# A change to a kernel

A Trainium2 kernel in raw Bass. Each change is traced through the code before it is run; then its result is given, and at the end why.

## The inputs

From the reference program:

~~~python
D_MODEL = 2048
BATCH = 1
SEQ = 256
DEPTH = 1
CHUNK = 64
EPS = 1e-6
S5_GROUPS = 32
S5_GROUP_DIM = 16
S5_WIDTH = S5_GROUPS * S5_GROUP_DIM
S5_STATE = 64
S5_DT_MIN = 1e-3
S5_DT_MAX = 1e-1
HG_HEADS = 6
HG_DK = 128
HG_DV = 128
HG_KEY_WIDTH = HG_HEADS * HG_DK
HG_WIDTH = HG_HEADS * HG_DV
ML_HEADS = 4
ML_DH = 192
ML_WIDTH = ML_HEADS * ML_DH
ML_CONV = 4
MIX_WIDTH = S5_WIDTH + HG_WIDTH + ML_WIDTH
N_BRANCH = 3
FFN_DIM = 5632
FFN_CONV = 3
IN_WIDTHS = (S5_WIDTH,
             HG_KEY_WIDTH, HG_KEY_WIDTH,
             HG_WIDTH, HG_WIDTH,
             ML_WIDTH, ML_WIDTH, ML_WIDTH,
             ML_HEADS, ML_HEADS,
             N_BRANCH * D_MODEL)
IN_TOTAL = 12040
_first_inputs = first_inputs
_narrow_inputs = first_inputs
Q_BLOCK = 128
D_PLE = 256
POOL_WIDTH = D_MODEL // 2
POOL_WINDOWS = (2, 4, 8, 16)
POOL_GROUPS = len(POOL_WINDOWS)
POOL_GROUP_WIDTH = POOL_WIDTH // POOL_GROUPS
V_HEAD = 128
MLA_HEADS = (D_MODEL // 2) // V_HEAD
QK_NOPE = 128
def setup_inputs(seed=0):
    out = dict(first_inputs(seed))
    for name, value in second_inputs(seed + 1).items():
        if name != "x":
            out[name + "_2"] = value
    return out
def setup_inputs(seed=0):
    import zlib
    import numpy as np
    out = dict(_drawn_inputs(seed))
    spreads = {}
    factors = {'mix_norm_gain_2': 8.0,
     'pool_scale_2': 7.062,
     'q_lat_gain_2': 8.0,
     'kv_lat_gain_2': 8.0,
     'w_uq_2': 4.839,
     'w_ukv_2': 3.541,
     'q_norm_gain_2': 8.0,
     'k_norm_gain_2': 8.0,
     'ffn_norm_gain_2': 8.0,
     'expert_u_2': 2.759,
     'ple_norm_gain_2': 64.0,
     'p_2': 3.546,
     'w_ple_gate_2': 5.296,
     'w_ple_proj_2': 3.546}
    for name, (base, spread) in spreads.items():
        noise = np.random.default_rng([zlib.crc32(name.encode()), seed]).standard_normal(out[name].shape)
        drawn = base * np.exp(spread * noise) if base else spread * noise
        out[name] = __import__('jax').numpy.asarray(drawn.astype(out[name].dtype))
    for name, factor in factors.items():
        out[name] = (out[name] * factor).astype(out[name].dtype)
    return out
~~~

## The kernel

This version passes the check below. Parts that the changes do not touch are left out, as marked.

~~~python
from contextlib import ExitStack
import numpy as np
import concourse.bass as bass
from concourse import mybir
F32 = mybir.dt.float32
F32R = mybir.dt.float32r
I32 = mybir.dt.int32
U32 = mybir.dt.uint32
ALU = mybir.AluOpType
ACT = mybir.ActivationFunctionType
AX = mybir.AxisListType
P = 128
T = 256
D = 2048
KD = D // P
EPS = 1e-6
SLOTS = 2
# ... lines 18 to 33 left out
PANELS = {}
# ... lines 35 to 40 left out
    PANELS[_name] = _n
    _n += _k
NPANELS = _n
def _runs():
    names, runs = list(PANELS) + [None], []
    for a, b in zip(names, names[1:]):
        first, end, split = PANELS[a], NPANELS if b is None else PANELS[b], a in SPLIT
# ... lines 48 to 55 left out
SPLIT = ("wout", "up", "down", "in2", "wout2", "pq", "eu", "ev", "pg")
# ... lines 57 to 63 left out
XQ = {name: 4 * k for k, name in enumerate(("merged", "ffn", "mix2", "y", "ffn2", "ple"))}
# ... lines 65 to 74 left out
CC = {}
# ... lines 76 to 89 left out
OUT = {}
# ... lines 91 to 93 left out
    OUT[_name] = _n
# ... lines 95 to 102 left out
class Count:
    def __init__(self, eng, sem):
        self.eng, self.sem, self.base, self.i, self.per, self.k = eng, sem, 0, None, 0, 0
    def value(self):
        return self.base + self.k if self.i is None else self.i * self.per + (self.base + self.k)
    def mark(self, ins):
        ins.then_inc(self.sem, 1)
        self.k += 1
    def link(self, ins):
        self.mark(ins)
        self.eng.wait_ge(self.sem, self.value())
    def enter(self, i, per):
        self.base, self.k, self.i, self.per = self.base + self.k, 0, i, per
    def leave(self, times):
        assert self.k == self.per, (self.k, self.per)
        self.base, self.k, self.i = self.base + times * self.per, 0, None
def two_blocks_kernel(nc, xT, stream, params, consts, mixc, pT, pos, outT):
    ctx = ExitStack()
    with ctx:
        def sem(name):
            return ctx.enter_context(nc.semaphore(name))
# ... lines 124 to 130 left out
        with nc.sbuf_tensor("hn1", [P, D * 2], F32) as hn1, nc.sbuf_tensor("spare1", [P, 4096], F32), \
                nc.sbuf_tensor("arena1", [P, ARENA1], F32) as arena1:
            pass
        with nc.sbuf_tensor("below_mixcon", [P, 8192 + 95 * T], F32), nc.sbuf_tensor("mixcon", [P, NMIX], F32) as mixcon:
            pass
        whi, wlo = (sb(name, [P, D], F32R) for name in ("whi", "wlo"))
        with nc.sbuf_tensor("parked", [P, 8192], F32) as parked:
            res2 = parked[:, 2 * T:2 * T + KD * T]
            pTs = parked[:, 28 * T:30 * T]
        xhi, xlo = (sb(name, [P, KD * T], F32R) for name in ("xhi", "xlo"))
        with nc.sbuf_tensor("arena3", [P, ARENA2 + KD * T], F32) as arena3:
            pass
        arena2 = sb("arena2", [P, ARENA2])
        res = sb("res", [P, KD * T])
        thi = [xhi[:, k * T:(k + 1) * T] for k in range(2)]
        tlo = [xlo[:, (14 + k) * T:(15 + k) * T] for k in range(2)]
        ps = ctx.enter_context(nc.psum_tensor("ps", [P, 8, BANK], F32))
# ... lines 148 to 156 left out
        def nx(n=KD):
            return area2(12288, n * T)
# ... lines 159 to 166 left out
        z2, y2 = area2(0, 17 * T), area2(W1 - 4096, KD * T)
# ... lines 168 to 175 left out
        ident, ones, iota = (con[:, CC[c]:CC[c] + P] for c in ("ident", "ones", "iota"))
        ZU, ZQ, ZF, ZI, ZG, ZC, ZV, ZO, ZIF, ZGA, ZGB = 0, 4, 10, 16, 22, 28, 34, 40, 46, 47, 63
# ... lines 178 to 198 left out
        merged = area(24 * T, KD * T)
# ... lines 200 to 203 left out
        qn, kn, qrope, krope, rq, sq, vtm = (area2(at2 + k * 2048, 2048) for k in range(7))
# ... lines 205 to 234 left out
        x_in, par_in, con_in, mix_in, pos_in, p_in, out_st = (sem(s) for s in (
            "x_in", "par_in", "con_in", "mix_in", "pos_in", "p_in", "out_st"))
        landed = [sem(f"landed{s}") for s in range(2 * SLOTS)]
# ... lines 238 to 244 stand in the diff
        evac_done = sem("evac_done")
        rms_sq, rms_ss, rms_ms, rms_rt, rms_out = (sem(s) for s in (
            "rms_sq", "rms_ss", "rms_ms", "rms_rt", "rms_out"))
        dve_step, act_step, pool_step = sem("dve_step"), sem("act_step"), sem("pool_step")
        S = {k: sem(k) for k in (
# ... lines 250 to 256 left out
            "ff_silu", "ff_out", "res_done",
# ... lines 258 to 263 left out
        def turn(i, per, v):
            return v if i is None else i * per + v
        def wait_landed(eng, n, half, i=None, per=0):
            eng.wait_ge(landed[2 * (n % SLOTS) + half], turn(i, 16 * per // SLOTS, 16 * (n // SLOTS + 1)))
        def high_parts(act, n, i=None, per=0):
            s, before = split_index(n), split_before(n)
            for g in range(4):
                if g % 2 == 0:
                    wait_landed(act, n, g // 2, i, per)
                if before is not None and g < 3:
                    act.wait_ge(quarter_used, turn(i, 3 * per, 3 * (s - 1) + g + 1))
                elif before is not None:
                    act.wait_ge(panel_done, turn(i, per, before + 1))
                act.activation(quarters(whi, g), quarters(ring[:, n % SLOTS, :], g), ACT.Copy).then_inc(w_hi, 1)
        def rests(eng, n, i=None, per=0):
            first, done = (0, w_lo_pool) if eng is nc.gpsimd else (1, w_lo_dve)
            for g in (first, first + 2):
                eng.wait_ge(w_hi, turn(i, 4 * per, 4 * split_index(n) + g + 1))
                eng.tensor_tensor(quarters(wlo, g), quarters(ring[:, n % SLOTS, :], g), quarters(whi, g).bitcast(F32),
                                  ALU.subtract).then_inc(done, 1)
        def rests_loop(eng, n, count):
            turns = count // 4 if count >= 8 else 0
            if turns:
                with eng.Fori(0, turns) as i:
                    for j in range(4):
                        rests(eng, n + j, i, 4)
            for j in range(4 * turns, count):
                rests(eng, n + j)
# ... lines 292 to 302 stand in the diff
            def fill(n, half=None, i=None):
                src = stream[n] if i is None else stream[bass.ds(i * 2 + n, 1)].rearrange("a p n -> p (a n)")
                for b in (0, 1) if half is None else (half,):
                    c = slice(b * D // 2, (b + 1) * D // 2)
                    sp.dma_start(ring[:, n % SLOTS, c], src[:, c]).then_inc(landed[2 * (n % SLOTS) + b], 16)
            def refill(n, split, i=None):
                if not split:
                    sp.wait_ge(panel_done, turn(i, 2, n - 1))
                    fill(n, None, i)
                    return
                for b in range(2):
                    v = turn(i, 4, 2 * split_index(n - 2) + b + 1)
# ... lines 315 to 319 left out
            sp.dma_start(res[:], xT).then_inc(x_in, 16)
# ... lines 321 to 323 left out
            for first, end, split in RUNS:
                first, end = first + SLOTS, min(end + SLOTS, NPANELS)
                turns = (end - first) // 2 if end - first >= 4 else 0
                if turns:
                    with sp.Fori(0, turns) as i:
                        for n in range(first, first + 2):
                            refill(n, split, i)
                for n in range(first + 2 * turns, end):
                    refill(n, split)
            for q in range(4):
                sp.wait_ge(S["out_ready"], 4 * q + 4)
                sp.dma_start(outT[:, q * 4 * T:(q + 1) * 4 * T], res[:, q * 4 * T:(q + 1) * 4 * T]).then_inc(out_st, 16)
# ... lines 336 to 338 left out
        def _(pe):
            def arrive(n, i=None, per=0):
                for half in range(2):
# ... lines 342 to 354 stand in the diff
            def quarter_ready(n, g, i=None, per=0):
                pe.wait_ge((w_lo_pool, w_lo_dve)[g % 2], turn(i, 2 * per, 2 * split_index(n) + g // 2 + 1))
            def products(out, k, hi, lo, start, stop, **kw):
                b = slice(k * P, (k + 1) * P)
                pe.matmul(out, whi[:, b], hi, start=start, stop=False, **kw)
                pe.matmul(out, whi[:, b], lo, start=False, stop=False, **kw)
                return pe.matmul(out, wlo[:, b], hi, start=False, stop=stop, **kw)
            def project_split(n, p, name, i=None):
                pe.wait_ge(evac_done, turn(i, 4, p - 3))
# ... lines 364 to 370 stand in the diff
                    mm.then_inc(quarter_used if g < 3 else panel_done, 1)
            def split_loop(n, p, count, name=None):
                if name:
                    project_split(n, p, name)
                done = 1 if name else 0
                turns = (count - done) // 4
                with pe.Fori(0, turns) as i:
                    for j in range(done, done + 4):
# ... lines 379 to 389 stand in the diff
                            project(n + j, p + j, src, i, 4, 4)
# ... lines 391 to 402 stand in the diff
                    for g in range(4):
                        quarter_ready(n + k, g, i, 4)
                        for m in range(4 * g, 4 * g + 4):
                            mm = products(ps[:, m // 2, (m % 2) * T:(m % 2 + 1) * T], m, thi[k % 2], tlo[k % 2],
                                          first and m % 2 == 0, end, skip_group_check=True)
                        mm.then_inc(quarter_used if g < 3 else panel_done, 1)
                one(0, first=True)
                turns = (count - 2) // 4
                with pe.Fori(0, turns) as i:
                    for k in range(1, 5):
                        one(k, i)
                for k in range(1 + 4 * turns, count):
# ... lines 415 to 422 stand in the diff
            def s5_inputs(g):
                pe.wait_ge(evac_done, g + 1)
                if g:
                    pe.wait_ge(S["s5_pre"], g)
                for j in range(4):
                    rows = slice(32 * j, 32 * j + 32)
# ... lines 429 to 448 left out
            for m in range(4):
                for k in range(4):
                    mm = pe.matmul(ps[:, 4 + m, 0:T], slot(n, 4 * m + k), yt(k), start=(k == 0), stop=(k == 3))
                mm.then_inc(S["s5_glu"] if m < 3 else panel_done, 1)
            def hg_values(h):
                if h == 0:
                    pe.wait_ge(evac_done, ZG)
# ... lines 456 to 516 left out
            pe.sem_inc(panel_done, 2)
# ... lines 518 to 567 left out
            def merge(m, i=None):
                n = PANELS["merge"] + 2 * m
                project(n, OUT["gc"] + m, hn1, i, 8, 4)
# ... lines 571 to 573 left out
                if m >= 2:
                    pe.wait_ge(S["branch_read"], m - 1 if i is None else i * 4 + (m - 1))
# ... lines 576 to 578 left out
                                   yt(k), start=k in (0, 4, 10), stop=k in (3, 9, 15), skip_group_check=True)
                mm.then_inc(panel_done, 1)
            for m in range(4):
                merge(m)
# ... lines 583 to 595 stand in the diff
            arrive(n)
            pe.wait_ge(S["po_d"], 1)
            for c in range(8):
# ... lines 599 to 603 left out
                mm.then_inc(S["po_y"] if c < 7 else panel_done, 1)
            pe.wait_ge(S["po_yc"], 8)
            sum_squares(4, sq, 4)
            sum_squares(5, sq[:, 4 * T:8 * T], 4, 5)
            pe.wait_ge(rms_out, 24)
            o = 0
            def small(n, blocks, src, m=P, width=P, last=False):
# ... lines 611 to 619 left out
                if last:
                    pe.wait_ge(S["at_q"], o)
                    pe.sem_inc(panel_done, 1)
# ... lines 623 to 631 left out
            for c in range(2):
# ... lines 633 to 643 left out
                pe.sem_inc(panel_done, 1)
# ... lines 645 to 664 left out
            def at_scores(h):
# ... lines 666 to 669 left out
                bank = ps[:, 4 + u, :]
# ... lines 671 to 689 left out
                          skip_group_check=True).then_inc(S["at_o"], 1)
            at_scores(0)
            for h in range(AH):
# ... lines 693 to 700 stand in the diff
            for b in range(2):
                if b:
                    pe.wait_ge(S["pk_sc"], 4)
                for c in range(16):
                    if c % 4 == 0 and b == 0:
                        pe.wait_ge(evac_done, OUT["eu"])
# ... lines 707 to 710 left out
            mm.then_inc(panel_done, 1)
            split_loop(PANELS["eu"], OUT["eu"], NK // 2)
# ... lines 713 to 719 left out
            def token(t, i=None):
                v = (lambda c: c if i is None else i * 16 + c)
                pe.wait_ge(S["oh1_done"], v(t + 1))
                if t % 4 < 2:
                    pe.wait_ge(S["oh2_done"], turn(i, 8, t // 4 * 2 + t % 4 + 1))
                else:
                    pe.wait_ge(S["oh2_act"], turn(i, 4, t // 4 + 1))
                if t % 4 == 0 and t >= 16:
                    pe.wait_ge(S["tok_ev"], t // 4 - 3 if i is None else i * 4 + (t // 4 - 3))
# ... lines 729 to 738 left out
            pe.wait_ge(S["res_done"], 16)
            pe.wait_ge(p_in, 16)
            for half in range(2):
# ... lines 742 to 750 left out
                mm.then_inc(panel_done, 1)
# ... lines 752 to 754 left out
        def _(dve):
# ... lines 756 to 770 left out
            def normalise(r, src, dst, gain, tiles, bank=4):
                dve.wait_ge(rms_ss, r + 1)
                rms_c["ms"].link(ts(rstd[:], ps[:, bank, 0:T], 1.0 / (tiles * P), EPS, ALU.mult, ALU.add))
                dve.wait_ge(rms_rt, r + 1)
                L(dve.reciprocal(rstd[:], rstd[:]))
                for k in range(tiles):
                    c = slice(k * T, (k + 1) * T)
                    last = stt(dst[:, c], src[:, c], pc(gain, k), rstd[:], ALU.mult, ALU.mult)
                    if (k + 1) % (tiles // 4) == 0:
                        rms_c["out"].link(last)
                    else:
                        step.mark(last)
# ... lines 783 to 796 left out
            def evac_add(p, j, i=None):
                n = panel_of(p)
                rests(dve, n + 1, i, 4)
                dve.wait_ge(panel_done, turn(i, 4, n + 1))
# ... lines 801 to 937 left out
            for k in range(6):
                x, w = zt(ZC + k), mca[:, k * T:(k + 1) * T]
                dve.wait_ge(evac_done, ZC + k + 1)
# ... lines 941 to 947 left out
            dve.wait_ge(evac_done, ZIF + 1)
# ... lines 949 to 994 left out
            def merge(m, i=None):
                v = (lambda c, per: c if i is None else i * per + c)
                gate = (lambda k: zt(k + m) if i is None else z[:, bass.ds(i * (4 * T) + (k + m) * T, T)])
                out = merged[:, m * T:(m + 1) * T] if i is None else merged[:, bass.ds(i * (4 * T) + m * T, T)]
                a, b = ps[:, 4 + 2 * (m % 2), 0:T], ps[:, 4 + 2 * (m % 2), T:2 * T]
                dve.wait_ge(panel_done, v(PANELS["merge"] + 2 * m + 2, 8))
                L(tt(mg[0], a, gate(ZGA), ALU.mult))
                L(tt(mg[1], b, gate(ZGB), ALU.mult))
                dve.wait_ge(evac_done, v(OUT["gc"] + m + 1, 4))
# ... lines 1004 to 1008 left out
            with dve.Fori(0, 3) as i:
                cs = (step, N["branch_read"], N["merged_done"])
                for c, per in zip(cs, (12, 4, 4)):
                    c.enter(i, per)
                for m in range(4, 8):
# ... lines 1014 to 1024 stand in the diff
                    p = OUT["up"] + 2 * u + half
                    rests(dve, PANELS["up"] + 2 * u + half + 1, i, 4)
                    w = (lambda c: par[:, bass.ds(i * 16 + (COL["fconv"] + 8 * u + 4 * half + c), 1)])
                    x = ps[:, p % 4, 0:T]
                    dve.wait_ge(panel_done, i * 4 + (PANELS["up"] + 2 * u + half + 1))
                    L(ts(f, x, w(2), w(3), ALU.mult, ALU.add))
                    L(stt(f[:, 1:T], x[:, 0:T - 1], w(1), f[:, 1:T], ALU.mult, ALU.add))
                    evac.link(stt(f[:, 2:T], x[:, 0:T - 2], w(0), f[:, 2:T], ALU.mult, ALU.add))
                dve.wait_ge(S["ff_silu"], i * 2 + (u + 1))
                tell("ff_out", tt(gff[:, bass.ds(i * (2 * T) + u * T, T)], fa, fb, ALU.mult))
            with dve.Fori(0, FT // 2) as i:
                for c, per in ((step, 8), (evac, 4), (N["ff_out"], 2)):
                    c.enter(i, per)
                for u in range(2):
                    ffn_pair(u, i)
                for c in (step, evac, N["ff_out"]):
                    c.leave(FT // 2)
            def add_all(n, src):
                dve.wait_ge(panel_done, n)
# ... lines 1044 to 1047 left out
            def tile_rest(k, src, before, i=None):
                dve.wait_ge(tile_hi, turn(i, 4, before + k + 1))
                c = src[:, k * T:(k + 1) * T] if i is None else src[:, bass.ds(i * (4 * T) + k * T, T)]
                tile_c.mark(tt(tlo[k % 2], c, thi[k % 2].bitcast(F32), ALU.subtract))
            def accumulation_rests(n, count, src, before):
                tile_rest(0, src, before)
                turns = (count - 1) // 4
                with dve.Fori(0, turns) as i:
                    tile_c.enter(i, 4)
# ... lines 1057 to 1059 left out
                    tile_c.leave(turns)
                for k in range(1 + 4 * turns, count):
                    tile_rest(k, src, before)
                    rests(dve, n + k)
# ... lines 1064 to 1071 stand in the diff
            for k in range(4):
                dst, d, a = pb[k % 2], 1 << k, 2 * k
                s3 = src[:, a * T:8 * T].rearrange("p (c t) -> p c t", t=T)
                d3 = dst[:, a * T:8 * T].rearrange("p (c t) -> p c t", t=T)
# ... lines 1076 to 1078 left out
                c = slice(a * T, (a + 2) * T)
                cnt = mc("invcnt", T, k * T).unsqueeze(1).to_broadcast([P, 2, T])
                L(tt(pb[2][:, c].rearrange("p (c t) -> p c t", t=T), dst[:, c].rearrange("p (c t) -> p c t", t=T), cnt, ALU.mult))
                rests(dve, PANELS["in2"] + 10 + 2 * k)
                last = tt(pb[2][:, c], pb[2][:, c], z2[:, c], ALU.subtract)
# ... lines 1084 to 1088 left out
            for c in range(8):
                if c < 7:
                    dve.wait_ge(S["po_y"], c + 1)
                else:
                    dve.wait_ge(panel_done, PANELS["pool"] + 1)
# ... lines 1094 to 1104 left out
            for o in range(28):
                dve.wait_ge(S["at_q"], o + 1)
                bank = ps[:, 4 + o % 4, :]
# ... lines 1108 to 1119 left out
            for r in range(2):
# ... lines 1121 to 1132 left out
                else:
                    L(stt(kn, kn, pc("kn_n"), rq, ALU.mult, ALU.mult))
                    tell("at_qn", ts(kro, z2t(16)[0:64, :], par[0:64, COL["kn_r"]:COL["kn_r"] + 1], None, ALU.mult))
                    dve.wait_ge(S["at_rot"], 2)
                    L(tt(ang, ps[0:64, 4, 0:T], sin, ALU.mult))
                    L(tt(kro, kro, cos, ALU.mult))
# ... lines 1139 to 1144 stand in the diff
                dve.wait_ge(S["at_s"], h + 1)
                if h >= 2:
                    dve.wait_ge(S["at_t"], h - 1)
# ... lines 1148 to 1154 left out
                tell("at_p", ts(sc[u][:, P:384], sc[u][:, P:384], k[:, 7:8], None, ALU.mult))
                if h:
                    dve.wait_ge(S["at_o"], h)
# ... lines 1158 to 1167 stand in the diff
                L(dve.max(vals[:, 0:8], src))
                L(dve.max_index(idx[:, 0:8], vals[:, 0:8], src))
                L(dve.match_replace(src, vals[:, 0:8], src, -3e38))
# ... lines 1171 to 1226 left out
            def rows(g, i=None):
                if g:
                    dve.wait_ge(S["tok_mm"], 4 * g if i is None else i * 16 + 4 * g)
# ... lines 1230 to 1235 left out
            dve.wait_ge(evac_done, OUT["pg"])
# ... lines 1237 to 1240 left out
            with dve.Fori(0, T // 16 - 1) as i:
                N["oh1_done"].enter(i, 16)
                N["tok_ev"].enter(i, 4)
# ... lines 1244 to 1246 left out
                N["oh1_done"].leave(T // 16 - 1)
                N["tok_ev"].leave(T // 16 - 1)
            dve.wait_ge(S["tok_mm"], T)
            weigh(T // 4 - 1)
            accumulation_rests(PANELS["ev"], NK, A, FT)
# ... lines 1252 to 1261 stand in the diff
                    rests(dve, PANELS["pg"] + j + 1, i, 4)
                dve.wait_ge(evac_done, turn(i, 4, OUT["pg"] + j + 1))
                c, r = (a[:, j * T:(j + 1) * T] if i is None else a[:, bass.ds(i * (4 * T) + j * T, T)] for a in (ppj, res))
                L(tt(c, c, gt[:, j % 4 * T:(j % 4 + 1) * T], ALU.mult))
                tell("out_ready", tt(r, r, c, ALU.add))
            with dve.Fori(0, KD // 4 - 1) as i:
                step.enter(i, 4)
                N["out_ready"].enter(i, 4)
                for j in range(4):
                    finish(j, i)
                step.leave(KD // 4 - 1)
                N["out_ready"].leave(KD // 4 - 1)
# ... lines 1274 to 1276 left out
        def _(act):
            step = Count(act, act_step)
            evac = Count(act, evac_done)
            sq_c, rt_c = Count(act, rms_sq), Count(act, rms_rt)
            N = {}
            def tell(name, ins):
                if name not in N:
                    N[name] = Count(act, S[name])
# ... lines 1285 to 1301 stand in the diff
                    x_high(act, name, q, nx())
            def accumulation_high(n, count, src, before):
                def tile(k, i=None):
                    act.wait_ge(panel_done, turn(i, 4, n + k - 1))
                    c = src[:, k * T:(k + 1) * T] if i is None else src[:, bass.ds(i * (4 * T) + k * T, T)]
                    fn(thi[k % 2], c, ACT.Copy).then_inc(tile_hi, 1)
                tile(0)
                turns = (count - 1) // 4
                with act.Fori(0, turns) as i:
# ... lines 1311 to 1313 left out
                for k in range(1 + 4 * turns, count):
                    tile(k)
                    high_parts(act, n + k)
            def read_outputs(n, p, count, dst, at):
                turns = 0 if count < 8 else (count - 1) // 4 if is_split(n) else count // 4
                if turns:
                    with act.Fori(0, turns) as i:
                        evac.enter(i, 4)
                        for j in range(4):
                            if is_split(n):
                                high_parts(act, n + j + 1, i, 4)
                            act.wait_ge(panel_done, i * 4 + (n + j + 1))
                            evac.link(fn(dst[:, bass.ds(i * (4 * T) + (at + j) * T, T)], ps[:, (p + j) % 4, 0:T], ACT.Copy))
                        evac.leave(turns)
                for j in range(4 * turns, count):
                    if is_split(n) and j < count - 1:
                        high_parts(act, n + j + 1)
                    act.wait_ge(panel_done, n + j + 1)
# ... lines 1332 to 1351 left out
            for m in range(4):
                if m < 3:
                    act.wait_ge(S["s5_glu"], m + 1)
                else:
                    act.wait_ge(panel_done, PANELS["glu"] + 1)
# ... lines 1357 to 1391 left out
            for c in range(2 * MH):
                h, half = c % MH, c // MH
                act.wait_ge(S["ml_qk"], c + 1)
                for mi, (tile, r0, rows, _) in enumerate(head_parts(h)):
                    x = ps[r0:r0 + rows, 4 + c % 4, mi * T:(mi + 1) * T]
                    dst = (mca[:, tile * T:(tile + 1) * T] if half else zt(ZC + tile))[r0:r0 + rows, :]
# ... lines 1398 to 1418 left out
            for k in range(4):
                ins = fn(zt(ZGA + 8 * k, 8), zt(ZGA + 8 * k, 8), ACT.Sigmoid)
                step.link(ins) if k < 3 else tell("sig_ab", ins)
            def gate(m, i=None):
                act.wait_ge(panel_done, PANELS["merge"] + 2 * m + 1 if i is None else i * 8 + (PANELS["merge"] + 2 * m + 1))
                if m >= 2:
                    act.wait_ge(S["branch_read"], m - 1 if i is None else i * 4 + (m - 1))
                evac.link(fn(mg[3 + m % 2], ps[:, (OUT["gc"] + m) % 4, 0:T], ACT.Sigmoid))
            for m in range(4):
                gate(m)
            with act.Fori(0, 3) as i:
                evac.enter(i, 4)
# ... lines 1431 to 1433 left out
                x_high(act, "merged", 0, merged, i)
                evac.leave(3)
            act.wait_ge(panel_done, PANELS["merge"] + 31)
# ... lines 1437 to 1445 stand in the diff
            with act.Fori(0, FT // 2) as i:
                N["ff_silu"].enter(i, 2)
                for u in range(2):
                    high_parts(act, PANELS["up"] + 2 * u + 1, i, 4)
                    high_parts(act, PANELS["up"] + 2 * u + 2, i, 4)
                    act.wait_ge(evac_done, i * 4 + (OUT["up"] + 2 * u + 1))
                    tell("ff_silu", fn(fa, fa, ACT.Silu))
                N["ff_silu"].leave(FT // 2)
# ... lines 1454 to 1464 stand in the diff
            read_outputs(PANELS["in2"], OUT["in2"], 17, z2, 0)
            for r in range(2):
                squares(z2t(8 + 4 * r, 4), sq[:, 4 * r * T:(4 * r + 4) * T], 4)
# ... lines 1468 to 1470 left out
            step.link(fn(cos, ang, ACT.Sin, scale=0.5))
            tell("rp_sin", fn(sin, ang, ACT.Sin))
            for r in range(2):
# ... lines 1474 to 1476 left out
                step.link(fn(sq, kn if r else qn, ACT.Square))
                if r:
                    tell("at_sq", fn(vsq[0:64, 0:T], z2t(16)[0:64, :], ACT.Square))
# ... lines 1480 to 1483 left out
            high_parts(act, PANELS["wout2"])
            act.wait_ge(S["po_yc"], 8)
            for q in range(2):
                x_high(act, "y", q, y2)
            for h in range(AH):
# ... lines 1489 to 1495 left out
                tell("at_tc", fn(pt[u], ps[:, 6, 0:384], ACT.Copy))
                if h == 5:
                    act.wait_ge(S["at_oc"], 4)
# ... lines 1499 to 1507 stand in the diff
            read_outputs(PANELS["pq"], OUT["pq"], 16, q2, 0)
            high_parts(act, PANELS["eu"])
            for g in range(8):
                if g < 7:
                    act.wait_ge(S["pk_s"], g + 1)
                else:
                    act.wait_ge(panel_done, PANELS["subk"] + 1)
                tell("pk_sc", fn(s12[:, g * BANK:(g + 1) * BANK], ps[:, 4 + g % 4, :], ACT.Copy))
            def experts(e, count):
                with act.Fori(0, count // 4) as i:
                    evac.enter(i, 4)
                    for j in range(4):
                        high_parts(act, PANELS["eu"] + e + j + 1, i, 4)
                        act.wait_ge(panel_done, i * 4 + (PANELS["eu"] + e + j + 1))
                        evac.link(fn(A[:, bass.ds(i * (4 * T) + (e + j) * T, T)], ps[:, j, 0:T], ACT.Gelu_apprx_tanh))
                    evac.leave(count // 4)
# ... lines 1524 to 1530 left out
            def two(g, i=None):
                for t in range(2):
                    c = T + 4 * g + 2 + t
                    e = et[:, c:c + 1] if i is None else et[:, bass.ds(i * 8 + c, 1)]
                    ins = fn(osq[:, t * P:(t + 1) * P], iota, ACT.Square, bias=e, scale=-1.0)
                    N["oh2_sq"].mark(ins) if t == 0 else N["oh2_sq"].link(ins)
                if g >= 2:
                    act.wait_ge(S["tok_mm"], turn(i, 8, 4 * g - 4))
                c = (g % 2 * 4 + 2) * P
                N["oh2_act"].link(fn(oh2[:, c:c + 2 * P], osq, ACT.Relu, bias=ones[:, 0:1], scale=-2.0))
            for g in range(2):
                two(g)
            with act.Fori(0, T // 8 - 1) as i:
                N["oh2_act"].enter(i, 2)
                N["oh2_sq"].enter(i, 4)
                for g in range(2, 4):
                    two(g, i)
                N["oh2_act"].leave(T // 8 - 1)
# ... lines 1549 to 1556 stand in the diff
            def embed(m, i=None):
                if m < KD - 1:
                    high_parts(act, PANELS["pg"] + m + 1, i, 4)
                act.wait_ge(panel_done, turn(i, 4, PANELS["pg"] + m + 1))
                if m >= 4:
                    act.wait_ge(S["out_ready"], turn(i, 4, m - 3))
                evac.link(fn(gt[:, m % 4 * T:(m % 4 + 1) * T], ps[:, m % 4, 0:T], ACT.Sigmoid))
            for m in range(4):
                embed(m)
            with act.Fori(0, 2) as i:
                evac.enter(i, 4)
                for m in range(4, 8):
                    embed(m, i)
                evac.leave(2)
            for m in range(KD - 4, KD):
                embed(m)
        @block.gpsimd
        def _(pool):
            ek = Count(pool, S["hg_ek"])
            for h in range(HG):
# ... lines 1577 to 1595 stand in the diff
            pool.wait_ge(panel_done, PANELS["ev"])
            pool.wait_ge(res_parked, 16)
            pool.dma_start(res2, outT).then_inc(res_back, 16)
            pool.dma_start(pTs, pT).then_inc(p_in, 16)
            o2 = Count(pool, S["oh2_done"])
            pool.wait_ge(S["pk_tc"], 1)
            def two(g, i=None):
                e = et[:, T + 4 * g:T + 4 * g + 2] if i is None else et[:, bass.ds(i * 8 + (T + 4 * g), 2)]
                if g >= 2:
                    pool.wait_ge(S["tok_mm"], 4 * g - 4 if i is None else i * 8 + (4 * g - 4))
                pstep.link(pool.tensor_copy(e4, e))
# ... lines 1607 to 1610 left out
                pool.wait_ge(o2.sem, o2.value())
# ... lines 1612 to 1614 left out
            with pool.Fori(0, T // 8 - 1) as i:
                o2.enter(i, 4)
                pstep.enter(i, 2)
                for g in range(2, 4):
                    two(g, i)
# ... lines 1620 to 1628 stand in the diff
def _columns(w, width=P):
    k, m = w.shape
    return w.reshape(k // P, P, m // width, width).transpose(2, 1, 0, 3).reshape(m // width, P, -1)
# ... lines 1632 to 1712 left out
    for name, src in (("mix", "mix_norm"), ("ffn", "ffn_norm"), ("final", "final_norm"), ("mix2", "mix_norm_gain_2"),
                      ("ffn2", "ffn_norm_gain_2"), ("ple", "ple_norm_gain_2"), ("s5_d", "s5_d"), ("b_glu", "s5_b_glu"),
                      ("hg_lb", "hg_lower_bounds"), ("hg_norm", "hg_norm"), ("conv_b", "ml_conv_b"), ("ml_norm", "ml_norm"),
                      ("pool_scale", "pool_scale_2"), ("q_lat", "q_lat_gain_2"), ("kv_lat", "kv_lat_gain_2")):
# ... lines 1717 to 1726 left out
    for name, src in (("qn", "q_norm_gain_2"), ("kn", "k_norm_gain_2")):
# ... lines 1728 to 1769 left out
~~~

## The check

Each version is built for the chip and then run in the instruction-level simulator with its race detector on. The run must end, and the outputs must be finite and agree with the reference within bounds. A version can fail by a data race, a semaphore race, a deadlock, NaN or inf, wrong values, a read of memory that it has not written, or a refusal by the build. The simulator fills memory that was never written with NaN and refuses most reads of bytes that still belong to an earlier tile.

## Change 1, to the kernel above

~~~diff
--- before.py
+++ after.py
@@ -238,7 +238,8 @@
         w_hi = sem("w_hi")
         w_lo_pool, w_lo_dve = sem("w_lo_pool"), sem("w_lo_dve")
         quarter_used = sem("quarter_used")
-        x_hi, x_lo = sem("x_hi"), sem("x_lo")
+        x_hi = sem("x_hi")
+        x_lo_pool, x_lo_dve = sem("x_lo_pool"), sem("x_lo_dve")
         tile_hi, tile_lo = sem("tile_hi"), sem("tile_lo")
         res_parked, res_back = sem("res_parked"), sem("res_back")
         panel_done = sem("panel_done")
@@ -292,11 +293,11 @@
         def x_high(act, name, q, src, i=None):
             c = slice(4 * q * T, 4 * (q + 1) * T) if i is None else bass.ds(i * (4 * T), 4 * T)
             act.activation(xhi[:, c], src[:, c], ACT.Copy).then_inc(x_hi, 1)
-        def x_rests(name, src, qs=range(4)):
-            for q in qs:
-                c = slice(4 * q * T, 4 * (q + 1) * T)
-                nc.gpsimd.wait_ge(x_hi, XQ[name] + q + 1)
-                nc.gpsimd.tensor_tensor(xlo[:, c], src[:, c], xhi[:, c].bitcast(F32), ALU.subtract).then_inc(x_lo, 1)
+        def x_rest(eng, name, src, q):
+            c = slice(4 * q * T, 4 * (q + 1) * T)
+            eng.wait_ge(x_hi, XQ[name] + q + 1)
+            eng.tensor_tensor(xlo[:, c], src[:, c], xhi[:, c].bitcast(F32), ALU.subtract) \
+                .then_inc(x_lo_dve if q % 2 else x_lo_pool, 1)
         block = ctx.enter_context(nc.Block())
         @block.sync
         def _(sp):
@@ -342,13 +343,15 @@
                     wait_landed(pe, n, half, i, per)
             def slot(n, k, m=P, rows=slice(0, P)):
                 return ring[rows, n % SLOTS, k * P:k * P + m]
-            def project(n, p, src, i=None, pern=0, perp=0):
+            def project(n, p, src, i=None, pern=0, perp=0, norm=None):
                 arrive(n, i, pern)
                 if i is not None:
                     pe.wait_ge(evac_done, i * perp + (p - 3))
                 elif p >= 4:
                     pe.wait_ge(evac_done, p - 3)
                 for k in range(KD):
+                    if norm is not None and k % 4 == 0:
+                        pe.wait_ge(rms_out, 4 * norm + k // 4 + 1)
                     mm = pe.matmul(ps[:, p % 4, 0:T], slot(n, k), src[:, k * T:(k + 1) * T],
                                    start=(k == 0), stop=(k == KD - 1))
                 mm.then_inc(panel_done, 1)
@@ -364,7 +367,7 @@
                 for g in range(4):
                     quarter_ready(n, g, i, 4)
                     if name:
-                        pe.wait_ge(x_lo, XQ[name] + g + 1)
+                        pe.wait_ge((x_lo_pool, x_lo_dve)[g % 2], XQ[name] // 2 + g // 2 + 1)
                     for k in range(4 * g, 4 * g + 4):
                         t = slice(k * T, (k + 1) * T)
                         mm = products(ps[:, p % 4, 0:T], k, xhi[:, t], xlo[:, t], k == 0, k == KD - 1)
@@ -379,11 +382,11 @@
                         project_split(n + j, p + j, None, i)
                 for j in range(done + 4 * turns, count):
                     project_split(n + j, p + j, None)
-            def project_loop(n, p, count, src):
+            def project_loop(n, p, count, src, first=None):
                 done = 4 if p == 0 else 0
                 turns = (count - done) // 4
                 for j in range(done):
-                    project(n + j, p + j, src)
+                    project(n + j, p + j, src, norm=first if j == 0 else None)
                 if turns > 1:
                     with pe.Fori(0, turns) as i:
                         for j in range(done, done + 4):
@@ -391,12 +394,28 @@
                     done += 4 * turns
                 for j in range(done, count):
                     project(n + j, p + j, src)
+            def square_quarter(r, sq, tiles, q, bank=4, i=None):
+                pe.wait_ge(rms_sq, turn(i, 1, 4 * r + q + 1))
+                n = tiles // 4
+                for k in range(n * q, n * q + n):
+                    x = sq[:, k * T:(k + 1) * T] if i is None else sq[:, bass.ds(i * (n * T) + k * T, T)]
+                    mm = pe.matmul(ps[:, bank, 0:T], ones, x, start=(k == 0), stop=(k == tiles - 1))
+                if q == 3:
+                    mm.then_inc(rms_ss, 1)
             def sum_squares(r, sq, tiles, bank=4):
-                for k in range(tiles):
-                    if k % (tiles // 4) == 0:
-                        pe.wait_ge(rms_sq, 4 * r + k // (tiles // 4) + 1)
-                    mm = pe.matmul(ps[:, bank, 0:T], ones, sq[:, k * T:(k + 1) * T], start=(k == 0), stop=(k == tiles - 1))
-                mm.then_inc(rms_ss, 1)
+                for q in range(4):
+                    square_quarter(r, sq, tiles, q, bank)
+            def split_residual(n, p, name, r):
+                for j in range(6):
+                    project_split(n + j, p + j, name if j == 0 else None)
+                square_quarter(r, nx(), KD, 0)
+                with pe.Fori(0, 2) as i:
+                    for j in range(6, 10):
+                        project_split(n + j, p + j, None, i)
+                    square_quarter(r, nx(), KD, 1, i=i)
+                for j in range(14, KD):
+                    project_split(n + j, p + j, None)
+                square_quarter(r, nx(), KD, 3)
             def accumulate_all(n, count, tiles_before):
                 def one(k, i=None, first=False, end=False):
                     pe.wait_ge(tile_lo, turn(i, 4, tiles_before + k + 1))
@@ -415,8 +434,7 @@
                     one(k, end=(k == count - 1))
             pe.wait_ge(con_in, 16)
             sum_squares(0, hn1, KD)
-            pe.wait_ge(rms_out, 4)
-            project_loop(PANELS["u"], 0, 4, hn1)
+            project_loop(PANELS["u"], 0, 4, hn1, first=0)
             pe.wait_ge(S["s5_bcopied"], 1)
             pe.wait_ge(panel_done, PANELS["s5"])
             pe.sem_inc(panel_done, 1)
@@ -583,13 +601,12 @@
             with pe.Fori(0, 3) as i:
                 for m in range(4, 8):
                     merge(m, i)
-            split_loop(PANELS["wout"], OUT["wout"], KD, "merged")
-            sum_squares(1, nx(), KD)
+            split_residual(PANELS["wout"], OUT["wout"], "merged", 1)
             split_loop(PANELS["up"], OUT["up"], 2 * FT, "ffn")
             pe.wait_ge(S["ff_out"], FT)
             pe.wait_ge(evac_done, OUT["in2"])
             accumulate_all(PANELS["down"], FT, 0)
-            sum_squares(2, nx(), KD)
+            sum_squares(2, nx(), KD, 0)
             sum_squares(3, nx(), KD)
             split_loop(PANELS["in2"], OUT["in2"], 17, "mix2")
             n = PANELS["pool"]
@@ -693,8 +710,7 @@
                 if h + 1 < AH:
                     at_scores(h + 1)
                 at_values(h)
-            split_loop(PANELS["wout2"], OUT["wout2"], KD, "y")
-            sum_squares(6, nx(), KD)
+            split_residual(PANELS["wout2"], OUT["wout2"], "y", 6)
             split_loop(PANELS["pq"], OUT["pq"], KD, "ffn2")
             n = PANELS["subk"]
             arrive(n)
@@ -1014,11 +1030,15 @@
                     merge(m, i)
                 for c in cs:
                     c.leave(3)
+            x_rest(dve, "merged", merged, 1)
             rests(dve, PANELS["wout"])
+            x_rest(dve, "merged", merged, 3)
             dve.wait_ge(evac_done, OUT["wout"])
             evac.base = OUT["wout"]
             add_residual(OUT["wout"], KD)
             normalise(1, res, nx(), "ffn", KD)
+            for q in (1, 3):
+                x_rest(dve, "ffn", nx(), q)
             N["ff_out"] = Count(dve, S["ff_out"])
             def ffn_pair(u, i):
                 for half, f in ((0, fa), (1, fb)):
@@ -1064,8 +1084,10 @@
             accumulation_rests(PANELS["down"], FT, gff, 0)
             rests(dve, PANELS["in2"])
             add_all(PANELS["down"] + FT, res)
-            normalise(2, res, res, "final", KD)
+            normalise(2, res, res, "final", KD, 0)
             normalise(3, res, nx(), "mix2", KD)
+            for q in (1, 3):
+                x_rest(dve, "mix2", nx(), q)
             rests_loop(dve, PANELS["in2"] + 1, 8)
             dve.wait_ge(evac_done, OUT["in2"] + 8)
             src = z2
@@ -1139,6 +1161,7 @@
                     L(tt(kro, kro, ang, ALU.add))
                     tell("at_done", tt(kr3, kro.unsqueeze(1).to_broadcast([64, AH, T]), rq3, ALU.mult))
             rests(dve, PANELS["wout2"])
+            x_rest(dve, "y", y2, 1)
             scale = 192 ** -0.5
             for h in range(AH):
                 u, k = h % 2, sm[:, 8 * h:8 * h + 8]
@@ -1158,10 +1181,13 @@
                     tell("at_oc", dve.tensor_copy(y2t(7 + h), ps[:, 7, 0:T]))
             dve.wait_ge(S["at_o"], AH)
             tell("at_oc", dve.tensor_copy(y2t(15), ps[:, 7, 0:T]))
+            x_rest(dve, "y", y2, 3)
             dve.wait_ge(evac_done, OUT["wout2"])
             evac.base, evac.k = OUT["wout2"], 0
             add_residual(OUT["wout2"], KD)
             normalise(6, res, nx(), "ffn2", KD)
+            for q in (1, 3):
+                x_rest(dve, "ffn2", nx(), q)
             rests_loop(dve, PANELS["pq"] + 1, 16 - 1)
             rests(dve, PANELS["eu"])
             def top16(vals, idx, src):
@@ -1252,10 +1278,12 @@
             dve.wait_ge(res_back, 16)
             add_all(PANELS["ev"] + NK, res2)
             normalise(7, res, nx(), "ple", KD)
+            x_rest(dve, "ple", nx(), 1)
             for b in range(8):
                 dve.wait_ge(panel_done, PANELS["pp"] + b // 4 + 1)
                 tell("pp_ev", dve.tensor_copy(ppj[:, b * BANK:(b + 1) * BANK], ps[:, b, :]))
             rests(dve, PANELS["pg"])
+            x_rest(dve, "ple", nx(), 3)
             N["out_ready"] = Count(dve, S["out_ready"])
             def finish(j, i=None):
                 if j < KD - 1:
@@ -1285,17 +1313,24 @@
                 N[name].link(ins)
             def fn(out, x, f, **kw):
                 return act.activation(out, x, f, **kw)
-            def squares(src, dst, tiles):
+            def squares(src, dst, tiles, ready=None):
                 for q in range(4):
+                    if ready:
+                        ready(q)
                     c = slice(q * tiles // 4 * T, (q + 1) * tiles // 4 * T)
                     sq_c.link(fn(dst[:, c], src[:, c], ACT.Square))
             def root(r):
                 act.wait_ge(rms_ms, r + 1)
                 rt_c.link(fn(rstd[:], rstd[:], ACT.Sqrt))
-            def high_loop(n, count):
-                with act.Fori(0, count // 4) as i:
+            def high_and_squares(n, p):
+                with act.Fori(0, 4) as i:
+                    sq_c.enter(i, 1)
                     for j in range(4):
                         high_parts(act, n + j, i, 4)
+                    act.wait_ge(evac_done, i * 4 + (p + 4))
+                    c = bass.ds(i * (4 * T), 4 * T)
+                    sq_c.link(fn(nx()[:, c], res[:, c], ACT.Square))
+                    sq_c.leave(4)
             def x_high_norm(r, name):
                 for q in range(4):
                     act.wait_ge(rms_out, 4 * r + q + 1)
@@ -1437,9 +1472,7 @@
             high_parts(act, PANELS["wout"])
             act.wait_ge(S["merged_done"], KD)
             x_high(act, "merged", 3, merged)
-            high_loop(PANELS["wout"] + 1, KD)
-            act.wait_ge(evac_done, OUT["up"])
-            squares(res, nx(), KD)
+            high_and_squares(PANELS["wout"] + 1, OUT["wout"])
             root(1)
             x_high_norm(1, "ffn")
             N["ff_silu"] = Count(act, S["ff_silu"])
@@ -1454,11 +1487,9 @@
             act.wait_ge(S["ff_out"], FT)
             accumulation_high(PANELS["down"], FT, gff, 0)
             high_parts(act, PANELS["in2"])
-            act.wait_ge(S["res_done"], 8)
-            squares(res, nx(), KD)
+            squares(res, nx(), KD, lambda q: act.wait_ge(S["res_done"], 2 * q + 2))
             root(2)
-            act.wait_ge(rms_out, 12)
-            squares(res, nx(), KD)
+            squares(res, nx(), KD, lambda q: act.wait_ge(rms_out, 9 + q))
             root(3)
             x_high_norm(3, "mix2")
             evac.base, evac.k = OUT["in2"], 0
@@ -1499,9 +1530,7 @@
                     x_high(act, "y", 2, y2)
             act.wait_ge(S["at_oc"], AH)
             x_high(act, "y", 3, y2)
-            high_loop(PANELS["wout2"] + 1, KD)
-            act.wait_ge(evac_done, OUT["pq"])
-            squares(res, nx(), KD)
+            high_and_squares(PANELS["wout2"] + 1, OUT["wout2"])
             root(6)
             x_high_norm(6, "ffn2")
             evac.base, evac.k = OUT["pq"], 0
@@ -1549,8 +1578,7 @@
                 N["oh2_sq"].leave(T // 8 - 1)
             act.wait_ge(S["tok_ev"], T // 4)
             accumulation_high(PANELS["ev"], NK, A, FT)
-            act.wait_ge(S["res_done"], 16)
-            squares(res, nx(), KD)
+            squares(res, nx(), KD, lambda q: act.wait_ge(S["res_done"], 2 * q + 10))
             root(7)
             x_high_norm(7, "ple")
             high_parts(act, PANELS["pg"])
@@ -1577,19 +1605,23 @@
                 pool.wait_ge(S["hg_eq"], h + 1)
                 ek.link(pool.tensor_tensor(hd.rearrange("p (l t) -> p l t", t=T), hd.rearrange("p (l t) -> p l t", t=T),
                                            hk[:, h * T:(h + 1) * T].unsqueeze(1).to_broadcast([P, 8, T]), ALU.mult))
-            x_rests("merged", merged, range(3))
+            for q in (0, 2):
+                x_rest(pool, "merged", merged, q)
             rests(pool, PANELS["wout"])
-            x_rests("merged", merged, (3,))
             rests_loop(pool, PANELS["wout"] + 1, KD)
-            x_rests("ffn", nx())
+            for q in (0, 2):
+                x_rest(pool, "ffn", nx(), q)
             pool.dma_start(posi, pos).then_inc(pos_in, 16)
             rests_loop(pool, PANELS["up"] + 1, 2 * FT + FT)
-            x_rests("mix2", nx())
+            for q in (0, 2):
+                x_rest(pool, "mix2", nx(), q)
             rests_loop(pool, PANELS["in2"] + 1, 16)
             rests(pool, PANELS["wout2"])
-            x_rests("y", y2)
+            for q in (0, 2):
+                x_rest(pool, "y", y2, q)
             rests_loop(pool, PANELS["wout2"] + 1, KD)
-            x_rests("ffn2", nx())
+            for q in (0, 2):
+                x_rest(pool, "ffn2", nx(), q)
             pool.dma_start(outT, res[:]).then_inc(res_parked, 16)
             rests_loop(pool, PANELS["pq"] + 1, KD - 1)
             rests_loop(pool, PANELS["eu"], NK + 1)
@@ -1620,9 +1652,8 @@
                 o2.leave(T // 8 - 1)
                 pstep.leave(T // 8 - 1)
             rests_loop(pool, PANELS["ev"] + 1, NK - 1)
-            x_rests("ple", nx(), range(3))
-            pool.wait_ge(panel_done, PANELS["pg"])
-            x_rests("ple", nx(), (3,))
+            for q in (0, 2):
+                x_rest(pool, "ple", nx(), q)
             rests_loop(pool, PANELS["pg"], KD)
 def _tiles(v):
     return v.reshape(-1, P).T
~~~

### Trace

1. Hunks in order.
   - `x_lo` becomes `x_lo_pool` and `x_lo_dve`. `x_rests` becomes `x_rest(eng, ...)`, with even quarters on GpSimd and odd quarters on DVE.
   - `project` and `project_loop` gain a per-quarter `rms_out` wait. `project_split` picks one of the two `x_lo` semaphores.
   - `square_quarter` and `split_residual` are new: PSUM bank 4 is summed between the projections of `wout` and `wout2`.
   - `sum_squares(2)` and `normalise(2)` move to bank 0.
   - DVE gains `x_rest` calls in six phases.
   - ACT gains `high_and_squares` and per-quarter `ready` waits on `res_done` and `rms_out`.
   - GpSimd loses the odd quarters and the `panel_done >= PANELS["pg"]` wait.

2. Do the split `x_lo` counts match? The names in order have XQ = 0, 4, 8, 12, 16, 20. PE waits for `XQ[name] // 2 + g // 2 + 1`. For `mix2` that is 5 for g=0,1 and 6 for g=2,3. GpSimd increments twice per name, q=0 then 2, in the order merged, ffn, mix2, y, ffn2, ple. DVE does q=1 then 3 in that same order. For `ple` the waits are 11 and 12, and 12 increments exist on each semaphore. Each has one incrementing engine, so no wait can be met by the wrong party.

3. Are the PE indices in `split_residual` right? j=0..5 are straight-line, j=6..9 run for i=0, j=10..13 for i=1, then 14 and 15. That covers 16 panels. The quarter call in the loop waits for `rms_sq >= i + 4r + 2`. With r=1 that is 6 for i=0 and 7 for i=1, which are quarters 1 and 2. The operand is at `i*1024 + k*256`, k=4..7, so tiles 4..7 and 8..11. `start` holds only at k=0 and `stop` only at k=15. `rms_ss` is raised once, at q=3. The interleaved projections use banks `p % 4`, 0..3, so their `start` clears never touch bank 4.

4. Can ACT, DVE and PE lock each other in that phase? ACT turn 0 does `high_parts` for wout+1..wout+4, then waits for `evac_done >= OUT+4`, which is panels 0..3 added. DVE's fourth `evac_add` runs `rests(n+1)` on wout+4, whose high parts come before the wait. PE does j=0..3 without needing wout+5. So evac_done arrives, quarter 0 is squared, and turn 1 gives wout+5..8.
   PE stands at j=5, which needs wout+5, and takes quarter 0 after it; quarter 0 is already squared by then. In the loop's first trip j=9 needs wout+9 from ACT turn 2, after quarter 1, which needs only panels up to 7. In the second trip j=13 needs turn 3, after quarter 2, panels up to 11. ACT's last turn does wout+13..16, where 16 is `up` panel 0, needing only quarters of wout+15 to be used. Then it waits for OUT+16. No wait points backwards.

5. Is `sq_c` counted well? `enter(i, 1)`, one `link`, `leave(4)`: the value is `i + base + 1`, and base grows by 4. For r=1 the base is 4 after r=0. PE's waits 5..8 agree.

6. Does writing `nx()` before the projection ends destroy live data? Quarter 0 is written after evac_done OUT+4, so after panel 0. Panel 0 waited for both `x_lo` semaphores, hence all reads of `merged` or `y2` by GpSimd and DVE are over, and ACT's own too, since each `x_rest` had waited for `x_hi`. PE from there reads only `xhi`, `xlo`, `whi`, `wlo` and `ones`, which are separate from arena2, plus `nx()` itself. An overlap of `y2` with `nx()` would therefore be harmless. The read of `res` is per quarter, after the four adds signalled on `evac_done`; the body of `add_residual` is left out, but the replaced wait used that same count.

7. Bank 4's earlier users: before `wout` they are the merge reads, closed by `merged_done` → `x_high` → PE's x_lo wait. Before `wout2` they are the score reads, closed by `at_oc` → `x_high` → PE. Neither leaves a simultaneous access.

8. Why bank 0 for r=2, and is it safe? ACT squares quarter 0 after `res_done >= 2`, while DVE is still adding later banks. `accumulate_all` puts tile m in bank m//2, so a quarter is two banks. PE then writes bank 0, which DVE has read. Bank 4 would have collided. `normalise(2, ..., 0)` reads bank 0 too. r=3 is on bank 4, after `rms_out >= 9`, which follows all of `add_all`. ACT overwrites `nx` only after DVE passed `rms_ss >= 3`, so PE's r=2 reads are over.

9. r=7 has the same earlier squares (`2 * q + 10`) but stays on bank 4. Where is `sum_squares(7)`? It is not printed. PE prints `pe.wait_ge(S["res_done"], 16)` before the `pp` loop. If the sum follows that wait, all banks have been read. If it precedes it, PE's bank 4 write after `res_done >= 10` would meet DVE's read of bank 4. In the version before, a sum placed earlier would have made that wait redundant, as ACT squared only after 16; that points to the sum lying after it. The position remains unseen.

10. The removed pool wait: `parked` shares space with `xhi` and `xlo`, 4096 columns each. `pTs` at 28T..30T is `xlo` tiles 12 and 13, in quarter 3. PE reads `pTs` in the `pp` panels. The new `x_rest(dve, "ple", nx(), 3)` follows the DVE loop that waits for `PANELS["pp"] + b // 4 + 1`, +2 at b=7, both `pp` panels. So the overwrite comes after the reads. Quarter 1 is tiles 4..7, clear of `pTs` and of `res2`'s tail in tiles 0 and 1. Quarter 2 is tiles 8..11, also clear; quarter 0 is gated by x_hi after `add_all`.

11. DVE order: `x_rest("merged", 1)` waits for ACT's second loop trip; q3 comes after `rests(wout)`, matching ACT's `high_parts(wout)` then `x_high(3)`. `x_rest("y", 1)` stands before the attention loop; ACT does `high_parts(wout2)`, waits `po_yc >= 8`, set earlier by DVE, then `x_high` 0 and 1 before attention. y q3 follows the final `at_oc`. For `ple` q1, ACT needs only `rms_out`, not `pp_ev`. No cycle.

12. Same-engine reads after writes on DVE, which the Trainium skill's VectorE page says need a semaphore: each `x_rest` waits for `x_hi`, and ACT raised that after a wait on DVE's own completion (`rms_out`, `merged_done`, `po_yc`, `at_oc`). The dtypes match those of `rests` on DVE.

13. `project(norm=0)`: waits 1..4 at k=0, 4, 8, 12 before reading each quarter of `hn1`, and later panels come behind on PE. DMA moves: `posi` and the park of `res` now follow q=2 instead of q=3. The park only reads `res`, complete since `rms_ss`; DVE still only reads it.

14. Weighing: no fault was found in the printed lines. The riskiest new access is PE's bank 4 write for r=7, closed by the printed `res_done >= 16` only if the unseen sum stands behind it. Next is the overwrite of `pTs`, closed by the DVE loop's `panel_done` wait. The forecast is a pass, with a bank race on r=7 as the remaining risk.

Verdict before the run: it passes the check (chance of passing: 80 in 100).

### Result

The version passed the check.

## Why change 1 passed

A near version failed with a data race:

~~~text
PsumBankConflict: PSUM bank conflict (core 0): DVE READ(ps) and the earlier PE WRITE(ps) both use PSUM bank 4, partitions 0-31, and nothing orders them: the earlier instruction is PE instruction #9233 and engine DVE is only synchronized with PE instructions through #9232.
Prior Instruction I-4292 :  PE Matmult wait:S[rms_sq]>=9 out=[dt.float32@ps_set+2048:[[4096, 128], [1, 256]]] in=[dt.float32@arena2_set+12288:[[31376, 128], [1, 256]], dt.float32@con_set+128:[[449, 128], [1, 128]]] start_tensor_calc=True stop_tensor_calc=False tile_size=(128, 128) tile_position=(0, 0) 
[cut]
~~~

From that version to this one:

~~~diff
--- before.py
+++ after.py
@@ -607,5 +607,5 @@
             pe.wait_ge(evac_done, OUT["in2"])
             accumulate_all(PANELS["down"], FT, 0)
-            sum_squares(2, nx(), KD)
+            sum_squares(2, nx(), KD, 0)
             sum_squares(3, nx(), KD)
             split_loop(PANELS["in2"], OUT["in2"], 17, "mix2")
@@ -1085,5 +1085,5 @@
             rests(dve, PANELS["in2"])
             add_all(PANELS["down"] + FT, res)
-            normalise(2, res, res, "final", KD)
+            normalise(2, res, res, "final", KD, 0)
             normalise(3, res, nx(), "mix2", KD)
             for q in (1, 3):
~~~

The easiest place to break is the norm sum for r=2. Change 1 lets ACT square quarter q once `S["res_done"], 2 * q + 2` is met. Quarter 0 therefore starts after two of the eight adds of `add_all`.

By `ps[:, m // 2, ...]`, tile m lies in bank m // 2. Those two adds have read banks 0 and 1, and DVE still has banks 2 to 7 to read. PE then waits for `rms_sq` 4·2+0+1 = 9 and writes its sum. `sum_squares(2, nx(), KD, 0)` puts it in bank 0, already read. `normalise(2, res, res, "final", KD, 0)` reads it there.

The near version lacked both 0s, so the default `bank=4` held. Its message names a PE Matmult waiting on `S[rms_sq]>=9` with output at ps+2048, which is 4·512, bank 4, against an unordered DVE read of bank 4. That read is likely the fifth add of `add_all`, whose body is left out.

The rule comes from the message. The Trainium skill's PSUM page agrees: two engines on one bank and quadrant raise `PSUM_COLLISION`, disjoint columns included. On a chip this is not run. The r=3 sum may stay in bank 4, because its squares wait for `rms_out` 9, which follows every add.

The trace in hindsight. Step 8 decided it: it found DVE still adding later banks, said bank 4 would have collided, and saw that bank 0 was already read. The near version's message confirms that. 

Step 9 rested on left-out lines: the place of `sum_squares(7)` is not printed. The pass settles for the simulator that r=7 in bank 4 is ordered, but shows neither where the call stands nor anything about the chip. Step 10's reads of `pTs` in the `pp` panels, step 7's earlier bank 4 users and step 6's body of `add_residual` also lean on left-out lines, and the passing run reported no race there.

To carry over. When a change lets a PSUM reduction start before another engine has finished reading a row of banks, check that the reduction's bank lies outside that row or is among those already read at the count waited for, and that its reader uses the same bank.
